# A change to a kernel

A Trainium2 kernel in Tile. Each change is traced through the code before it is run; then its result is given, and at the end why.

## The inputs

From the reference program:

~~~python
D_MODEL = 2048
BATCH = 1
SEQ = 512
DEPTH = 1
N_MIXERS = 2
GRID_W = 64
NA_HEADS = 16
NA_HEAD_DIM = D_MODEL // NA_HEADS
WIN_H = 8
WIN_W = 16
ML_PROJ_FACTOR = 2
ML_INNER = ML_PROJ_FACTOR * D_MODEL
ML_HEADS = 4
ML_HEAD_DIM = ML_INNER // ML_HEADS
ML_QKV_BLOCK = 4
ML_CONV_K = 4
ML_CHUNK = 64
MLP_HIDDEN = 4 * D_MODEL
RMS_EPS = 1e-6
LN_EPS = 1e-5
kernel_name = 'hybrid_natten_mlstm_encoder'
_drawn_inputs = setup_inputs
def setup_inputs(seed: int = 0) -> dict:
    key = jax.random.key(seed)
    ks = iter(jax.random.split(key, 32))
    nrm = lambda shape, s: jax.random.normal(next(ks), shape, jnp.float32) * s
    n_a = (DEPTH + N_MIXERS - 1) // N_MIXERS
    n_m = DEPTH // N_MIXERS
    D, I, NH = D_MODEL, ML_INNER, ML_HEADS
    f_bias = jnp.tile(jnp.linspace(3.0, 6.0, NH, dtype=jnp.float32), 2)
    return {
        'x': nrm((BATCH, SEQ, D), 1.0),
        'norm_mix': 1.0 + nrm((DEPTH, D), 0.02),
        'norm_mlp': 1.0 + nrm((DEPTH, D), 0.02),
        'na_w_qkv': nrm((n_a, D, 3 * D), D ** -0.5),
        'na_q_gain': 1.0 + nrm((n_a, NA_HEAD_DIM), 0.02),
        'na_k_gain': 1.0 + nrm((n_a, NA_HEAD_DIM), 0.02),
        'na_rel_bias': nrm((n_a, NA_HEADS, 2 * WIN_H - 1, 2 * WIN_W - 1), 0.1),
        'na_w_o': nrm((n_a, D, D), D ** -0.5),
        'ml_w_up': nrm((n_m, D, 2 * I), D ** -0.5),
        'ml_conv_w': nrm((n_m, ML_CONV_K, I), ML_CONV_K ** -0.5),
        'ml_conv_b': nrm((n_m, I), 0.02),
        'ml_w_q': nrm((n_m, I // ML_QKV_BLOCK, ML_QKV_BLOCK, ML_QKV_BLOCK), ML_QKV_BLOCK ** -0.5),
        'ml_w_k': nrm((n_m, I // ML_QKV_BLOCK, ML_QKV_BLOCK, ML_QKV_BLOCK), ML_QKV_BLOCK ** -0.5),
        'ml_w_v': nrm((n_m, I // ML_QKV_BLOCK, ML_QKV_BLOCK, ML_QKV_BLOCK), ML_QKV_BLOCK ** -0.5),
        'ml_w_ig': nrm((n_m, 3 * I, 2 * NH), (3 * I) ** -0.5),
        'ml_b_ig': nrm((n_m, 2 * NH), 0.1),
        'ml_w_fg': nrm((n_m, 3 * I, 2 * NH), (3 * I) ** -0.5),
        'ml_b_fg': f_bias[None, :] + nrm((n_m, 2 * NH), 0.1),
        'ml_out_norm': 1.0 + nrm((n_m, I), 0.02),
        'ml_skip': 1.0 + nrm((n_m, I), 0.02),
        'ml_w_down': nrm((n_m, I, D), I ** -0.5),
        'mlp_w1': nrm((DEPTH, D, MLP_HIDDEN), D ** -0.5),
        'mlp_w2': nrm((DEPTH, MLP_HIDDEN, D), MLP_HIDDEN ** -0.5),
    }
def setup_inputs(seed=0):
    import zlib
    import numpy as np
    out = dict(_drawn_inputs(seed))
    spreads = {}
    factors = {'norm_mix': 8.0,
     'norm_mlp': 8.889,
     'na_q_gain': 8.0,
     'na_k_gain': 8.0,
     'na_rel_bias': 3.809}
    for name, (base, spread) in spreads.items():
        noise = np.random.default_rng([zlib.crc32(name.encode()), seed]).standard_normal(out[name].shape)
        drawn = base * np.exp(spread * noise) if base else spread * noise
        out[name] = __import__('jax').numpy.asarray(drawn.astype(out[name].dtype))
    for name, factor in factors.items():
        out[name] = (out[name] * factor).astype(out[name].dtype)
    return out
~~~

## The kernel

This version passes the check below.

~~~python
from contextlib import ExitStack
import numpy as np
import concourse.bass as bass
import concourse.tile as tile
from concourse import mybir
from concourse.masks import make_identity
from concourse._compat import with_exitstack
F32 = mybir.dt.float32
F32R = mybir.dt.float32r
BF16 = mybir.dt.bfloat16
AF = mybir.ActivationFunctionType
ALU = mybir.AluOpType
AX = mybir.AxisListType
P = 128
T = 512
D = 2048
KT = D // P
ROWS, COLS = 8, 64
HEADS = 16
WIN_W = 16
HID = 8192
NCH = HID // D
QB = 4
NG = D // T
EPS = 1e-6
SCALE = float(P) ** -0.5
NEG = -3.0e38
KEYS = ((0, 3), (0, 1), (1, 2), (2, 3))
REACH = ((0, 1), (1, 2), (2, 3), (3, 0))
SPAN = ((0, 192, 64), (64, 320, 0), (192, 448, 0), (320, 512, 0))
WARM = 8
STEP, WAIT, PAIR = 1, 5, 3
class Unit:
    def __init__(self, name, src, act, done, kind):
        self.name, self.src, self.act, self.done, self.kind = name, src, act, done, kind
        self.n = KT // 4 if kind == "narrow" else KT
        self.raw, self.parts, self.ps = {}, {}, None
        self.load, self.before, self.after, self.lag = None, None, None, 0
@with_exitstack
def natten_mlp_kernel(ctx, tc, x_t, gains, w_qkv, bias, w_o, w1, w2, out_t):
    nc = tc.nc
    const = ctx.enter_context(tc.tile_pool(name="const", bufs=1))
    act = ctx.enter_context(tc.tile_pool(name="act", bufs=KT))
    res = ctx.enter_context(tc.tile_pool(name="res", bufs=KT))
    work = ctx.enter_context(tc.tile_pool(name="work", bufs=32))
    raw = ctx.enter_context(tc.tile_pool(name="raw", bufs=5))
    hl = ctx.enter_context(tc.tile_pool(name="hl", bufs=4))
    small = ctx.enter_context(tc.tile_pool(name="small", bufs=8))
    psum = ctx.enter_context(tc.tile_pool(name="psum", bufs=8, space=bass.MemoryType.PSUM))
    def wtile(name, dt=F32):
        return work.tile([P, T], dt, tag="w", name=name)
    def bank(name):
        return psum.tile([P, T], F32, tag="b", name=name)
    def ttile(name):
        return small.tile([P, T], F32, tag="t", name=name, bufs=2)
    def pair(in_act, name):
        if in_act:
            return (act.tile([P, T], F32R, tag="h", name=f"{name}h"), act.tile([P, T], F32R, tag="l", name=f"{name}l"))
        return wtile(f"{name}h", F32R), wtile(f"{name}l", F32R)
    def split(*args, **kwargs):
        steps = split_steps(*args, **kwargs)
        while True:
            try:
                next(steps)
            except StopIteration as end:
                return end.value
    def split_steps(src, name, in_act=False, gain=None):
        h, l = pair(in_act, name)
        if gain is None:
            nc.scalar.activation(h, src, AF.Copy)
            yield STEP
            nc.vector.tensor_tensor(out=l, in0=src, in1=h.bitcast(F32), op=ALU.subtract)
        else:
            nc.scalar.activation(h, src, AF.Copy, scale=gain)
            yield STEP
            nc.vector.scalar_tensor_tensor(out=l, in0=src, scalar=gain, in1=h.bitcast(F32),
                                           op0=ALU.mult, op1=ALU.subtract)
        return h, l
    warm = const.tile([P, T], BF16, name="warm")
    nc.vector.memset(warm, 1.0)
    ps = bank("warm")
    for _ in range(WARM):
        nc.tensor.matmul(out=ps, lhsT=warm[:, :P], rhs=warm, start=True, stop=True)
    gain = const.tile([P, 2 * KT + 2], F32, name="gain")
    nc.scalar.dma_start(out=gain, in_=gains)
    g_mix, g_mlp = gain[:, :KT], gain[:, KT:2 * KT]
    g_q, g_k = gain[:, 2 * KT:2 * KT + 1], gain[:, 2 * KT + 1:]
    nc.scalar.preload_act_table_set("natural_log_exp_and_others")
    ident = const.tile([P, P], F32, name="ident")
    make_identity(nc, ident)
    ones_r = {}
    for n in (P, D):
        tmp = ttile(f"ones_{n}")
        nc.vector.memset(tmp[:, :P], 1.0 / n)
        ones_r[n] = const.tile([P, P], F32R, name=f"ones_r_{n}")
        nc.vector.tensor_copy(out=ones_r[n], in_=tmp[:, :P])
    eps = const.tile([P, 1], F32, name="eps")
    nc.vector.memset(eps, EPS)
    side = []
    pos = [0]
    def later(lag, fn):
        side.append((pos[0] + lag, fn))
    def start(steps):
        wait = next(steps, None)
        if wait is not None:
            later(wait, lambda: start(steps))
    def run_side(until):
        while True:
            due = sorted((s for s in side if s[0] <= until), key=lambda s: s[0])
            if not due:
                return
            for s in due:
                side.remove(s)
                s[1]()
    def load_raw(u, i):
        if i % 2:
            return
        t = raw.tile([P, 2, T], F32, tag="raw", name=f"w_{u.name}_{i}")
        if u.load is not None and i == 0:
            for m in range(2):
                nc.sync.dma_start(out=t[:, m], in_=u.src[m * P:(m + 1) * P])
                u.load(m)
        elif u.kind != "narrow":
            nc.sync.dma_start(out=t, in_=u.src[i * P:(i + 2) * P].rearrange("(k p) n -> p k n", p=P))
        else:
            nc.sync.dma_start(out=t.rearrange("p a (k n) -> p (a k) n", n=P),
                              in_=u.src[i * T:(i + 2) * T].rearrange("(k p) n -> p k n", p=P))
        if u.load is not None and i:
            u.load(i)
            u.load(i + 1)
        u.raw[i], u.raw[i + 1] = t[:, 0], t[:, 1]
    def split_raw(u, i, gap):
        h = hl.tile([P, T], F32R, tag="wh", name=f"wh_{u.name}_{i}")
        l = hl.tile([P, T], F32R, tag="wl", name=f"wl_{u.name}_{i}")
        s = u.raw.pop(i)
        u.parts[i] = (h, l)
        if gap:
            nc.scalar.activation(h, s, AF.Copy)
            yield gap
        else:
            nc.vector.tensor_copy(out=h, in_=s)
        nc.vector.tensor_tensor(out=l, in0=s, in1=h.bitcast(F32), op=ALU.subtract)
    def multiply(u, i):
        if u.ps is None:
            u.ps = [bank(f"mm_{u.name}_{j}") for j in range(1 if u.kind == "narrow" else 4)]
        wh, wl = u.parts.pop(i)
        ops = []
        for n in range(4):
            c = slice(n * P, (n + 1) * P)
            k, ps = (4 * i + n, u.ps[0]) if u.kind == "narrow" else (i, u.ps[n])
            ah, al = u.act[k]
            if u.kind == "tokens":
                halves = ((ah[:, c], wh), (ah[:, c], wl), (al[:, c], wh))
            else:
                halves = ((wh[:, c], ah), (wh[:, c], al), (wl[:, c], ah))
            ops += [(ps, k, m, a, b) for m, (a, b) in enumerate(halves)]
        if pos[0] == 0:
            ops.sort(key=lambda op: op[2])
        for n, (ps, k, m, a, b) in enumerate(ops):
            nc.tensor.matmul(out=ps, lhsT=a, rhs=b, start=(k == 0 and m == 0), stop=(k == KT - 1 and m == 2))
            if n % 3 == 2:
                pos[0] += 1
                if n < 11:
                    run_side(pos[0])
    def run(chunks):
        AHEAD, LOAD = 3, 9
        loaded = prepared = 0
        for n, (u, i) in enumerate(chunks):
            while loaded < min(n + LOAD + 1, len(chunks)):
                load_raw(*chunks[loaded])
                loaded += 1
            if u.before is not None and n:
                u.before(i)
            while prepared < min(n + (AHEAD if n else 1) + 1, len(chunks)):
                start(split_raw(*chunks[prepared], 0 if prepared == 0 else 2 * STEP))
                prepared += 1
            if n == 0:
                u.before(i)
            multiply(u, i)
            if u.after is not None:
                u.after(i)
            if i == u.n - 1 and u.lag:
                later(u.lag, lambda u=u: u.done(u.ps))
            elif i == u.n - 1:
                u.done(u.ps)
            run_side(pos[0])
    rstd = const.tile([P, T], F32, name="rstd")
    def inverse_rms(sq, n, name, new):
        half = P // 2
        t = ttile(f"{name}t")
        nc.scalar.activation(t[:half], sq[half:], AF.Copy)
        yield STEP
        nc.vector.tensor_tensor(out=t[:half], in0=t[:half], in1=sq[:half], op=ALU.add)
        yield STEP
        parts = new(f"{name}s", F32R)
        nc.scalar.activation(parts[:half], t[:half], AF.Copy)
        yield STEP
        nc.vector.tensor_tensor(out=parts[half:], in0=t[:half], in1=parts[:half].bitcast(F32), op=ALU.subtract)
        yield WAIT
        ms = bank(f"ms_{name}")
        nc.tensor.matmul(out=ms, lhsT=ones_r[n], rhs=parts, start=True, stop=True)
        yield STEP
        y, r = new(f"{name}y", F32), new(f"{name}n", F32)
        nc.scalar.activation(y, ms, AF.Ln, bias=eps)
        yield STEP
        nc.scalar.activation(y, y, AF.Exp, scale=-0.5)
        yield STEP
        nc.scalar.activation(r, y, AF.Square, scale=0.5 ** 0.5)
        yield STEP
        nc.vector.scalar_tensor_tensor(out=r, in0=ms, scalar=eps, in1=r, op0=ALU.add, op1=ALU.mult)
        yield STEP
        nc.vector.scalar_tensor_tensor(out=r, in0=r, scalar=-1.5, in1=y, op0=ALU.add, op1=ALU.mult)
        yield STEP
        return r, y
    xa, xt = [], {}
    sq_sum = const.tile([P, T], F32, name="sq_sum")
    r_mix = const.tile([P, QB], F32, name="r_mix")
    def load_x(k):
        xt[k] = wtile(f"x_{k}")
        nc.sync.dma_start(out=xt[k], in_=x_t[k * P:(k + 1) * P])
    def enter_x(k):
        xa.append(split(xt[k], f"x{k}", in_act=True, gain=g_mix[:, k:k + 1]))
    def add_square(k, total, src, sq):
        nc.scalar.activation(sq if k else total, src, AF.Square)
        if k:
            nc.gpsimd.tensor_tensor(out=total, in0=total, in1=sq, op=ALU.add)
    def norm_x():
        r, _ = yield from inverse_rms(sq_sum, D, "x", wtile)
        nc.scalar.activation(rstd, r, AF.Copy, scale=-1.0)
        ps = bank("r_mix")
        for j in range(QB):
            nc.tensor.transpose(out=ps[:, j * P:(j + 1) * P], in_=rstd[:, j * P:(j + 1) * P], identity=ident)
        nc.vector.tensor_copy(out=r_mix, in_=ps[:, ::P])
    oa = [None] * HEADS
    heads_out = []
    vs = {}
    bts = {}
    def enter_head(h):
        oa[h] = split(heads_out[h], f"oa_{h}", in_act=True)
    def load_bias(h):
        if h < HEADS:
            bts[h] = wtile(f"bt_{h}")
            nc.sync.dma_start(out=bts[h], in_=bias[h])
    def v_done(g):
        def done(ps):
            vs[g] = [split(ps[j], f"v{g}_{j}", gain=r_mix[:, j:j + 1]) for j in range(QB)]
        return done
    class Head:
        def __init__(self, h):
            self.h = h
            self.p = {}
        def normed(self, which, gain, ps):
            name = f"{which}{self.h}"
            q = wtile(f"{name}r")
            nc.vector.tensor_tensor(out=q, in0=ps[0], in1=rstd, op=ALU.mult)
            yield STEP
            sq = ttile(f"{name}q")
            nc.scalar.activation(sq, q, AF.Square)
            yield STEP
            r, y = yield from inverse_rms(sq, P, name, wtile)
            cut = 64 if which == "q" else 0
            for dst, src in ((slice(cut, T), slice(0, T - cut)), (slice(0, cut), slice(T - cut, T))):
                if src.start < T:
                    nc.vector.scalar_tensor_tensor(out=y[:, dst], in0=q[:, src], scalar=gain, in1=r[:, src],
                                                   op0=ALU.mult, op1=ALU.mult)
            yield STEP
            return (yield from split_steps(y, name))
        def query(self, ps):
            self.q = yield from self.normed("q", g_q, ps)
        def attend(self, ps):
            h = self.h
            load_bias(h + 1)
            self.k = yield from self.normed("k", g_k, ps)
            yield WAIT
            start(self.scores(0))
            yield PAIR
            yield from self.scores(1)
            yield WAIT
            pt = []
            for n in range(2):
                ps = bank(f"pt_{h}_{n}")
                for i, tile_ in enumerate((2 * n, 2 * n + 1)):
                    for m, b in enumerate(REACH[tile_]):
                        key = KEYS[b].index(tile_) * P
                        nc.tensor.transpose(out=ps[:, (2 * i + m) * P:(2 * i + m + 1) * P],
                                            in_=self.p[b][:, key:key + P], identity=ident)
                pt.append(ps)
            yield STEP
            for n in range(2):
                ph, pl = yield from split_steps(pt[n], f"p{h}_{n}")
                pt += [(ph[:, :256], pl[:, :256]), (ph[:, 256:], pl[:, 256:])]
            yield WAIT
            o = bank(f"o_{h}")
            c = slice((h % 4) * P, (h % 4 + 1) * P)
            for n, (ph, pl) in enumerate(pt[2:]):
                vh, vl = (z[:, c] for z in vs[h // 4][n])
                q0, q1, off = SPAN[n]
                ph, pl, dst = ph[:, off:off + q1 - q0], pl[:, off:off + q1 - q0], o[:, q0:q1]
                for m, (a, b) in enumerate(((vh, ph), (vh, pl), (vl, ph))):
                    nc.tensor.matmul(out=dst, lhsT=a, rhs=b, start=(n + m == 0), stop=(n == 3 and m == 2),
                                     skip_group_check=True)
            yield STEP
            r = res.tile([P, T], F32, tag="r", name=f"at_{h}")
            nc.scalar.activation(r, o, AF.Copy)
            heads_out.append(r)
            if h == HEADS - 1:
                enter_head(h)
        def scores(self, n):
            h = self.h
            s = bank(f"s_{h}_{n}")
            for i in range(2):
                b = 2 * n + i
                q = [z[:, b * P:(b + 1) * P] for z in self.q]
                if b == 0:
                    k = [z.rearrange("p (n m) -> p n m", m=P)[:, 0::3, :] for z in self.k]
                else:
                    k = [z[:, (b - 1) * P:(b + 1) * P] for z in self.k]
                o = s[:, i * 256:(i + 1) * 256]
                nc.tensor.matmul(out=o, lhsT=q[0], rhs=k[0], start=True, stop=False)
                nc.tensor.matmul(out=o, lhsT=q[0], rhs=k[1], start=False, stop=False)
                nc.tensor.matmul(out=o, lhsT=q[1], rhs=k[0], start=False, stop=True)
            yield STEP
            t = wtile(f"t_{h}_{n}")
            halves = [t[:, i * 256:(i + 1) * 256] for i in range(2)]
            if n == 0:
                nc.vector.scalar_tensor_tensor(out=t, in0=s, scalar=SCALE, in1=bts[h], op0=ALU.mult, op1=ALU.add)
            else:
                bt = bts.pop(h)
                for i in range(2):
                    nc.vector.scalar_tensor_tensor(out=halves[i], in0=s[:, i * 256:(i + 1) * 256], scalar=SCALE,
                                                   in1=bt[:, 256:], op0=ALU.mult, op1=ALU.add)
            yield STEP
            st = small.tile([P, 6], F32, tag="st", name=f"st_{h}_{n}")
            nc.vector.tensor_reduce(out=st[:, 0:2], in_=t.rearrange("p (b k) -> p b k", b=2), axis=AX.X, op=ALU.max,
                                    negate=True)
            yield STEP
            for i in range(2):
                nc.scalar.activation(halves[i], halves[i], AF.Exp, bias=st[:, i:i + 1], accum_out=st[:, 2 + i:3 + i])
            yield STEP
            nc.vector.reciprocal(out=st[:, 4:6], in_=st[:, 2:4])
            for i in range(2):
                nc.vector.tensor_scalar(out=halves[i], in0=halves[i], scalar1=st[:, 4 + i:5 + i], scalar2=None,
                                        op0=ALU.mult)
                self.p[2 * n + i] = halves[i]
    def run_on(steps):
        return lambda ps: start(steps(ps))
    units = []
    for g in range(NG):
        u = Unit(f"v{g}", w_qkv[:, 2 * D + g * T:2 * D + (g + 1) * T], xa, v_done(g), "tokens")
        units.append(u)
        for h in range(4 * g, 4 * g + 4):
            hd = Head(h)
            units.append(Unit(f"q{h}", w_qkv[:, h * P:(h + 1) * P], xa, run_on(hd.query), "narrow"))
            units.append(Unit(f"k{h}", w_qkv[:, D + h * P:D + (h + 1) * P], xa, run_on(hd.attend), "narrow"))
    def enter_ahead(i):
        for k in ((0, 1) if i == 0 else (i + 1,) if i + 1 < KT else ()):
            enter_x(k)
        if i == KT // 2:
            load_bias(0)
    def squares(i):
        add_square(i, sq_sum, xt[i], xt[i])
        if i == KT - 1:
            start(norm_x())
    units[0].after = squares
    units[0].load, units[0].lag = load_x, 12 * STEP + WAIT + 2
    units[0].before = enter_ahead
    units[-1].after = lambda i: later(2, lambda: enter_head(i))
    acc, xb = [], []
    def load_residual(g):
        def before(i):
            if g == 0 and i + 4 < HEADS - 1:
                enter_head(i + 4)
            if i == 0:
                for f in range(4 * g, 4 * g + 4):
                    acc.append(res.tile([P, T], F32, tag="r", name=f"acc_{f}"))
                    nc.sync.dma_start(out=acc[f], in_=x_t[f * P:(f + 1) * P])
        return before
    def o_done(g):
        def done(ps):
            for f in range(4 * g, 4 * g + 4):
                nc.vector.tensor_tensor(out=acc[f], in0=ps[f % 4], in1=acc[f], op=ALU.add)
                xb.append(split(acc[f], f"a{f}", gain=g_mlp[:, f:f + 1]))
                add_square(f, sq_sum, acc[f], ttile(f"asq_{f}") if f else None)
            if g == NG - 1:
                start(norm_a())
        return done
    def norm_a():
        yield 8
        r, _ = yield from inverse_rms(sq_sum, D, "a", lambda name, dt: act.tile([P, T], dt, tag="h", name=name))
        nc.scalar.activation(rstd, r, AF.Copy, scale=-1.0)
    for g in range(NG):
        u = Unit(f"o{g}", w_o[:, g * T:(g + 1) * T], oa, o_done(g), "wide")
        u.before = load_residual(g)
        units.append(u)
    ha = {}
    def h_done(c):
        def done(ps):
            for s in ps:
                z = ttile(f"z_{c}_{len(ha[c])}")
                nc.vector.scalar_tensor_tensor(out=z, in0=s, scalar=0.0, in1=rstd, op0=ALU.max, op1=ALU.mult)
                nc.scalar.activation(z, z, AF.Square)
                ha[c].append(split(z, f"ha_{c}_{len(ha[c])}", in_act=True))
        return done
    def y_done(c, f0):
        def done(ps):
            for f, s in enumerate(ps, f0):
                nc.vector.tensor_tensor(out=acc[f], in0=acc[f], in1=s, op=ALU.add)
                if c == NCH - 1:
                    nc.sync.dma_start(out=out_t[f * P:(f + 1) * P], in_=acc[f])
        def last(ps):
            f = KT - 1
            for i, queue in enumerate((nc.sync, nc.scalar)):
                half = slice(i * 256, (i + 1) * 256)
                nc.vector.tensor_tensor(out=acc[f][:, half], in0=acc[f][:, half], in1=ps[0][:, half], op=ALU.add)
                queue.dma_start(out=out_t[f * P:(f + 1) * P, half], in_=acc[f][:, half])
        if c == NCH - 1 and f0 == KT - 1:
            return last
        return done
    for c in range(NCH):
        ha[c] = []
        for g in range(NG):
            col = c * D + g * T
            units.append(Unit(f"h{c}_{g}", w1[:, col:col + T], xb, h_done(c), "wide"))
        rows = slice(c * D, (c + 1) * D)
        for g in range(NG):
            if c == NCH - 1 and g == NG - 1:
                for f in range(4 * g, 4 * g + 4):
                    units.append(Unit(f"y{c}_{g}_{f}", w2[rows, f * P:(f + 1) * P], ha[c], y_done(c, f), "narrow"))
            else:
                units.append(Unit(f"y{c}_{g}", w2[rows, g * T:(g + 1) * T], ha[c], y_done(c, 4 * g), "wide"))
    run([(u, i) for u in units for i in range(u.n)])
    run_side(1 << 30)
def kernel(**inputs):
    import concourse.bacc as bacc
    from concourse.bass_utils import run_bass_kernel_spmd
    a = {k: np.asarray(v) for k, v in inputs.items()}
    rb = a["na_rel_bias"][0]
    bias = np.full((HEADS, P, 2 * 2 * P), NEG, np.float32)
    r = np.arange(ROWS)[:, None, None]
    i = np.arange(ROWS)[None, None, :]
    u = np.arange(WIN_W)[None, :, None]
    for cl in range(WIN_W):
        rows = slice(cl * ROWS, (cl + 1) * ROWS)
        first, off = (u - cl + 7, P) if cl < 8 else (u - (cl - 8) + 15, 0)
        bias[:, rows, off:off + P] = rb[:, i - r + 7 + 0 * u, first + 0 * (i + r)].reshape(HEADS, ROWS, P)
        off = 2 * P + cl * ROWS
        bias[:, rows, off:off + P] = rb[:, i - r + 7 + 0 * u, u + 7 + 0 * (i + r)].reshape(HEADS, ROWS, P)
    ins = {
        "x_t": a["x"].reshape(ROWS, COLS, D).transpose(2, 1, 0).reshape(D, T),
        "gains": np.concatenate([a["norm_mix"].reshape(KT, P), a["norm_mlp"].reshape(KT, P),
                                 a["na_q_gain"].reshape(1, P), a["na_k_gain"].reshape(1, P)]).T,
        "w_qkv": a["na_w_qkv"][0],
        "bias": bias,
        "w_o": a["na_w_o"][0],
        "w1": a["mlp_w1"][0],
        "w2": a["mlp_w2"][0],
    }
    nc = bacc.Bacc("TRN2", target_bir_lowering=False, num_devices=1)
    arrays, args = {}, []
    for name, v in ins.items():
        v = np.ascontiguousarray(v)
        arrays[f"in_{name}"] = v
        args.append(nc.dram_tensor(f"in_{name}", v.shape, mybir.dt.from_np(v.dtype), kind="ExternalInput").ap())
    out = nc.dram_tensor("out_0", (D, T), F32, kind="ExternalOutput").ap()
    with tile.TileContext(nc) as tc:
        natten_mlp_kernel(tc, *args, out)
    res = run_bass_kernel_spmd(nc, [arrays], core_ids=[0])
    y = res.results[0]["out_0"].reshape(D, COLS, ROWS).transpose(2, 1, 0)
    return np.ascontiguousarray(y).reshape(a["x"].shape)
~~~

## The check

Each version is built for the chip and then run in the instruction-level simulator with its race detector on. The run must end, and the outputs must be finite and agree with the reference within bounds. A version can fail by a data race, a semaphore race, a deadlock, NaN or inf, wrong values, a read of memory that it has not written, or a refusal by the build. The simulator fills memory that was never written with NaN and refuses most reads of bytes that still belong to an earlier tile. Tile gives a tile its slot at its first write; tiles of one tag take their slots in the order in which the code first writes them, while other ready work may be reordered; a deadlock over slots is found when the kernel is built.

## Change 1, to the kernel above

~~~diff
--- before.py
+++ after.py
@@ -25,6 +25,9 @@
 EPS = 1e-6
 SCALE = float(P) ** -0.5
 NEG = -3.0e38
+HALF = T // 2
+NB = KT // 4
+TILES, RAWS, HLS = 73, 6, 3
 KEYS = ((0, 3), (0, 1), (1, 2), (2, 3))
 REACH = ((0, 1), (1, 2), (2, 3), (3, 0))
 SPAN = ((0, 192, 64), (64, 320, 0), (192, 448, 0), (320, 512, 0))
@@ -36,26 +39,38 @@
         self.n = KT // 4 if kind == "narrow" else KT
         self.raw, self.parts, self.ps = {}, {}, None
         self.load, self.before, self.after, self.lag = None, None, None, 0
+class Pair:
+    FIRST, SECOND = (1, 5, 6, 4), (2, 3, 7)
+    BANK = {1: "x", 2: "x", 5: "z", 3: "z", 6: "y", 7: "y", 4: "w"}
+    QUARTER = {1: (0, 0), 5: (0, 1), 6: (1, 1), 4: (1, 0), 2: (1, 0), 3: (1, 1), 7: (0, 1)}
+    CHAIN = {5: 1, 6: 5, 4: 6, 7: 3}
+    def __init__(self, name, w, row, col, comb, take):
+        self.name, self.w, self.row, self.col, self.comb, self.take = name, w, row, col, comb, take
+        self.raw, self.parts, self.banks, self.after = {}, {}, {}, None
+        self.t, self.u, self.p4, self.p5 = {}, {}, {}, {}
+    def chunks(self):
+        return [(self, (m, b)) for stage in (self.FIRST, self.SECOND) for b in range(NB) for m in stage]
+    def quarter(self, m, b):
+        r, c = self.QUARTER[m]
+        r, c = self.row + (4 * b + 2 * r) * P, self.col + c * T
+        return self.w[r:r + 2 * P, c:c + T].rearrange("(k p) n -> p k n", p=P)
 @with_exitstack
 def natten_mlp_kernel(ctx, tc, x_t, gains, w_qkv, bias, w_o, w1, w2, out_t):
     nc = tc.nc
     const = ctx.enter_context(tc.tile_pool(name="const", bufs=1))
-    act = ctx.enter_context(tc.tile_pool(name="act", bufs=KT))
-    res = ctx.enter_context(tc.tile_pool(name="res", bufs=KT))
-    work = ctx.enter_context(tc.tile_pool(name="work", bufs=32))
-    raw = ctx.enter_context(tc.tile_pool(name="raw", bufs=5))
-    hl = ctx.enter_context(tc.tile_pool(name="hl", bufs=4))
+    tiles = ctx.enter_context(tc.tile_pool(name="tiles", bufs=TILES))
+    raw = ctx.enter_context(tc.tile_pool(name="raw", bufs=RAWS))
+    hl = ctx.enter_context(tc.tile_pool(name="hl", bufs=HLS))
+    dram = ctx.enter_context(tc.tile_pool(name="dram", bufs=1, space=bass.MemoryType.DRAM))
     small = ctx.enter_context(tc.tile_pool(name="small", bufs=8))
     psum = ctx.enter_context(tc.tile_pool(name="psum", bufs=8, space=bass.MemoryType.PSUM))
     def wtile(name, dt=F32):
-        return work.tile([P, T], dt, tag="w", name=name)
+        return tiles.tile([P, T], dt, tag="w", name=name)
     def bank(name):
         return psum.tile([P, T], F32, tag="b", name=name)
     def ttile(name):
-        return small.tile([P, T], F32, tag="t", name=name, bufs=2)
-    def pair(in_act, name):
-        if in_act:
-            return (act.tile([P, T], F32R, tag="h", name=f"{name}h"), act.tile([P, T], F32R, tag="l", name=f"{name}l"))
+        return wtile(name)
+    def pair(name):
         return wtile(f"{name}h", F32R), wtile(f"{name}l", F32R)
     def split(*args, **kwargs):
         steps = split_steps(*args, **kwargs)
@@ -64,8 +79,8 @@
                 next(steps)
             except StopIteration as end:
                 return end.value
-    def split_steps(src, name, in_act=False, gain=None):
-        h, l = pair(in_act, name)
+    def split_steps(src, name, gain=None):
+        h, l = pair(name)
         if gain is None:
             nc.scalar.activation(h, src, AF.Copy)
             yield STEP
@@ -113,6 +128,10 @@
                 side.remove(s)
                 s[1]()
     def load_raw(u, i):
+        if isinstance(u, Pair):
+            t = u.raw[i] = raw.tile([P, 2, T], F32, tag="raw", name=f"w_{u.name}_{i[0]}")
+            nc.sync.dma_start(out=t, in_=u.quarter(*i))
+            return
         if i % 2:
             return
         t = raw.tile([P, 2, T], F32, tag="raw", name=f"w_{u.name}_{i}")
@@ -128,18 +147,79 @@
         if u.load is not None and i:
             u.load(i)
             u.load(i + 1)
-        u.raw[i], u.raw[i + 1] = t[:, 0], t[:, 1]
-    def split_raw(u, i, gap):
-        h = hl.tile([P, T], F32R, tag="wh", name=f"wh_{u.name}_{i}")
-        l = hl.tile([P, T], F32R, tag="wl", name=f"wl_{u.name}_{i}")
-        s = u.raw.pop(i)
-        u.parts[i] = (h, l)
-        if gap:
+        u.raw[i] = t
+    def split_raw(u, i, first):
+        if not isinstance(u, Pair) and i % 2:
+            return
+        name = f"{u.name}_{i[0] if isinstance(u, Pair) else i}"
+        s = u.raw[i]
+        if isinstance(u, Pair):
+            m, b = i
+            if m in u.CHAIN:
+                nc.vector.tensor_tensor(out=s, in0=s, in1=u.raw[u.CHAIN[m], b], op=ALU.add)
+                yield STEP
+        h = hl.tile([P, 2, T], F32R, tag="wh", name=f"wh_{name}")
+        l = hl.tile([P, 2, T], F32R, tag="wl", name=f"wl_{name}")
+        if isinstance(u, Pair):
+            u.parts[i] = (h, l)
+        else:
+            u.parts[i], u.parts[i + 1] = (h[:, 0], l[:, 0]), (h[:, 1], l[:, 1])
+        if first:
+            nc.vector.tensor_copy(out=h[:, 0], in_=s[:, 0])
+            nc.vector.tensor_tensor(out=l[:, 0], in0=s[:, 0], in1=h[:, 0].bitcast(F32), op=ALU.subtract)
+            nc.scalar.activation(h[:, 1], s[:, 1], AF.Copy)
+            nc.vector.tensor_tensor(out=l[:, 1], in0=s[:, 1], in1=h[:, 1].bitcast(F32), op=ALU.subtract)
+        else:
             nc.scalar.activation(h, s, AF.Copy)
-            yield gap
-        else:
-            nc.vector.tensor_copy(out=h, in_=s)
-        nc.vector.tensor_tensor(out=l, in0=s, in1=h.bitcast(F32), op=ALU.subtract)
+            yield 2 * STEP
+            nc.vector.tensor_tensor(out=l, in0=s, in1=h.bitcast(F32), op=ALU.subtract)
+    def multiply_pair(u, i):
+        m, b = i
+        x = u.BANK[m]
+        if x not in u.banks:
+            u.banks[x] = [bank(f"{x}_{u.name}_{j}") for j in range(2)]
+        wh, wl = u.parts.pop(i)
+        ah, al = u.comb[b][m]
+        for k in range(2):
+            for j in range(2):
+                c = slice(k * HALF + j * P, k * HALF + (j + 1) * P)
+                for n, (a, w) in enumerate(((ah, wh), (ah, wl), (al, wh))):
+                    nc.tensor.matmul(out=u.banks[x][j], lhsT=a[:, c], rhs=w[:, k],
+                                     start=(m in u.FIRST and b + k + n == 0), stop=(b == NB - 1 and k == 1 and n == 2),
+                                     skip_group_check=True)
+                pos[0] += 1
+                if 2 * k + j < 3:
+                    run_side(pos[0])
+        if b == NB - 1:
+            start(evict(u, m))
+        if u.after is not None:
+            u.after(m, b)
+        run_side(pos[0])
+    def evict(u, m):
+        x, n = u.banks[u.BANK[m]], u.name
+        for j in range(2):
+            if m == 1:
+                u.t[j] = wtile(f"t_{n}_{j}")
+                nc.scalar.activation(u.t[j], x[j], AF.Copy)
+            elif m == 5:
+                u.p5[j] = wtile(f"p5_{n}_{j}")
+                nc.scalar.activation(u.p5[j], x[j], AF.Copy, scale=-1.0)
+            elif m == 6:
+                u.u[j] = wtile(f"u_{n}_{j}")
+                nc.vector.tensor_tensor(out=u.u[j], in0=x[j], in1=u.t[j], op=ALU.subtract)
+            elif m == 4:
+                u.p4[j] = wtile(f"p4_{n}_{j}")
+                nc.scalar.activation(u.p4[j], x[j], AF.Copy)
+            elif m == 2:
+                u.take(j, 0, x[j], None)
+            elif m == 3:
+                u.take(j, 1, x[j], u.u.pop(j))
+            else:
+                v = u.t.pop(j)
+                nc.vector.tensor_tensor(out=v, in0=x[j], in1=v, op=ALU.subtract)
+                u.take(2 + j, 0, u.p4.pop(j), v)
+                u.take(2 + j, 1, u.p5.pop(j), v, ALU.subtract)
+            yield STEP
     def multiply(u, i):
         if u.ps is None:
             u.ps = [bank(f"mm_{u.name}_{j}") for j in range(1 if u.kind == "narrow" else 4)]
@@ -163,17 +243,20 @@
                 if n < 11:
                     run_side(pos[0])
     def run(chunks):
-        AHEAD, LOAD = 3, 9
         loaded = prepared = 0
         for n, (u, i) in enumerate(chunks):
-            while loaded < min(n + LOAD + 1, len(chunks)):
+            while loaded < len(chunks) and loaded <= n + (4 if isinstance(chunks[loaded][0], Pair) else 9):
                 load_raw(*chunks[loaded])
                 loaded += 1
-            if u.before is not None and n:
+            if not isinstance(u, Pair) and u.before is not None and n:
                 u.before(i)
-            while prepared < min(n + (AHEAD if n else 1) + 1, len(chunks)):
-                start(split_raw(*chunks[prepared], 0 if prepared == 0 else 2 * STEP))
+            while prepared < len(chunks) and prepared <= n + (
+                    1 if n == 0 else 2 if isinstance(chunks[prepared][0], Pair) else 3):
+                start(split_raw(*chunks[prepared], prepared == 0))
                 prepared += 1
+            if isinstance(u, Pair):
+                multiply_pair(u, i)
+                continue
             if n == 0:
                 u.before(i)
             multiply(u, i)
@@ -184,7 +267,7 @@
             elif i == u.n - 1:
                 u.done(u.ps)
             run_side(pos[0])
-    rstd = const.tile([P, T], F32, name="rstd")
+    rstd = wtile("rstd")
     def inverse_rms(sq, n, name, new):
         half = P // 2
         t = ttile(f"{name}t")
@@ -213,13 +296,13 @@
         yield STEP
         return r, y
     xa, xt = [], {}
-    sq_sum = const.tile([P, T], F32, name="sq_sum")
+    sq_sum = wtile("sq_sum")
     r_mix = const.tile([P, QB], F32, name="r_mix")
     def load_x(k):
         xt[k] = wtile(f"x_{k}")
         nc.sync.dma_start(out=xt[k], in_=x_t[k * P:(k + 1) * P])
     def enter_x(k):
-        xa.append(split(xt[k], f"x{k}", in_act=True, gain=g_mix[:, k:k + 1]))
+        xa.append(split(xt[k], f"x{k}", gain=g_mix[:, k:k + 1]))
     def add_square(k, total, src, sq):
         nc.scalar.activation(sq if k else total, src, AF.Square)
         if k:
@@ -236,7 +319,7 @@
     vs = {}
     bts = {}
     def enter_head(h):
-        oa[h] = split(heads_out[h], f"oa_{h}", in_act=True)
+        oa[h] = split(heads_out[h], f"oa_{h}")
     def load_bias(h):
         if h < HEADS:
             bts[h] = wtile(f"bt_{h}")
@@ -300,7 +383,7 @@
                     nc.tensor.matmul(out=dst, lhsT=a, rhs=b, start=(n + m == 0), stop=(n == 3 and m == 2),
                                      skip_group_check=True)
             yield STEP
-            r = res.tile([P, T], F32, tag="r", name=f"at_{h}")
+            r = wtile(f"at_{h}")
             nc.scalar.activation(r, o, AF.Copy)
             heads_out.append(r)
             if h == HEADS - 1:
@@ -365,70 +448,196 @@
     units[0].load, units[0].lag = load_x, 12 * STEP + WAIT + 2
     units[0].before = enter_ahead
     units[-1].after = lambda i: later(2, lambda: enter_head(i))
-    acc, xb = [], []
+    acc = []
+    x1_t = [dram.tile([T, T], F32, name=f"x1_{g}", tag=f"x1_{g}") for g in range(NG)]
+    xc = [{} for _ in range(NB)]
+    sq_a = wtile("sq_a")
+    def parts_of(dst, m, src, name):
+        h, l = pair(name)
+        view = lambda z: z.rearrange("p (k n) -> p k n", k=2)
+        nc.scalar.activation(view(h), src, AF.Copy)
+        yield STEP
+        nc.vector.tensor_tensor(out=view(l), in0=src, in1=view(h).bitcast(F32), op=ALU.subtract)
+        dst[m] = (h, l)
+        yield STEP
+    def left_sides(dst, xa_, xb_, name, first, second, held):
+        a11, a21, a12, a22 = (z[:, :, c:c + HALF] for z in (xa_, xb_) for c in (0, HALF))
+        def new(what):
+            return wtile(f"{what}_{name}").rearrange("p (k n) -> p k n", k=2)
+        if first:
+            s1, s2, s4 = new("s1"), new("s2"), new("s4")
+            nc.vector.tensor_tensor(out=s1, in0=a22, in1=a21, op=ALU.subtract)
+            yield STEP
+            yield from parts_of(dst, 1, a11, f"a1_{name}")
+            nc.vector.tensor_tensor(out=s2, in0=a11, in1=s1, op=ALU.subtract)
+            yield STEP
+            yield from parts_of(dst, 5, s1, f"a5_{name}")
+            nc.vector.tensor_tensor(out=s4, in0=a12, in1=s2, op=ALU.subtract)
+            yield STEP
+            yield from parts_of(dst, 6, s2, f"a6_{name}")
+            yield from parts_of(dst, 4, a22, f"a4_{name}")
+            held[name] = s4
+        if second:
+            yield from parts_of(dst, 2, a12, f"a2_{name}")
+            s3 = new("s3")
+            nc.vector.scalar_tensor_tensor(out=s3, in0=a11, scalar=-1.0, in1=a21, op0=ALU.mult, op1=ALU.subtract)
+            yield from parts_of(dst, 3, held.pop(name), f"a3_{name}")
+            yield from parts_of(dst, 7, s3, f"a7_{name}")
     def load_residual(g):
         def before(i):
             if g == 0 and i + 4 < HEADS - 1:
                 enter_head(i + 4)
             if i == 0:
                 for f in range(4 * g, 4 * g + 4):
-                    acc.append(res.tile([P, T], F32, tag="r", name=f"acc_{f}"))
+                    acc.append(wtile(f"acc_{f}"))
                     nc.sync.dma_start(out=acc[f], in_=x_t[f * P:(f + 1) * P])
         return before
+    def two(name):
+        return raw.tile([P, 2, T], F32, tag="two", name=name, bufs=2)
+    def enter_acc(g):
+        yield (36 if g == 2 else 0) + STEP
+        xa_, xb_ = two(f"xa_{g}"), two(f"xb_{g}")
+        for i, dst in enumerate((xa_[:, 0], xa_[:, 1], xb_[:, 0], xb_[:, 1])):
+            f = 4 * g + i
+            nc.scalar.activation(dst, acc[f], AF.Copy, scale=g_mlp[:, f:f + 1])
+            yield STEP
+        yield from left_sides(xc[g], xa_, xb_, f"x{g}", True, True, {})
     def o_done(g):
         def done(ps):
-            for f in range(4 * g, 4 * g + 4):
-                nc.vector.tensor_tensor(out=acc[f], in0=ps[f % 4], in1=acc[f], op=ALU.add)
-                xb.append(split(acc[f], f"a{f}", gain=g_mlp[:, f:f + 1]))
-                add_square(f, sq_sum, acc[f], ttile(f"asq_{f}") if f else None)
-            if g == NG - 1:
-                start(norm_a())
+            for i, f in enumerate(range(4 * g, 4 * g + 4)):
+                nc.vector.tensor_tensor(out=acc[f], in0=ps[i], in1=acc[f], op=ALU.add)
+                nc.gpsimd.dma_start(out=x1_t[g][i * P:(i + 1) * P], in_=acc[f])
+                add_square(f, sq_a, acc[f], ttile(f"asq_{f}") if f else None)
+            start(enter_acc(g))
         return done
+    r_a = const.tile([P, QB], F32, name="r_a")
     def norm_a():
-        yield 8
-        r, _ = yield from inverse_rms(sq_sum, D, "a", lambda name, dt: act.tile([P, T], dt, tag="h", name=name))
-        nc.scalar.activation(rstd, r, AF.Copy, scale=-1.0)
+        r, _ = yield from inverse_rms(sq_a, D, "a", wtile)
+        ps = bank("r_a")
+        for j in range(QB):
+            nc.tensor.transpose(out=ps[:, j * P:(j + 1) * P], in_=r[:, j * P:(j + 1) * P], identity=ident)
+        yield STEP
+        nc.vector.tensor_scalar(out=r_a, in0=ps[:, ::P], scalar1=-1.0, scalar2=None, op0=ALU.mult)
     for g in range(NG):
         u = Unit(f"o{g}", w_o[:, g * T:(g + 1) * T], oa, o_done(g), "wide")
         u.before = load_residual(g)
         units.append(u)
-    ha = {}
-    def h_done(c):
-        def done(ps):
-            for s in ps:
-                z = ttile(f"z_{c}_{len(ha[c])}")
-                nc.vector.scalar_tensor_tensor(out=z, in0=s, scalar=0.0, in1=rstd, op0=ALU.max, op1=ALU.mult)
-                nc.scalar.activation(z, z, AF.Square)
-                ha[c].append(split(z, f"ha_{c}_{len(ha[c])}", in_act=True))
-        return done
-    def y_done(c, f0):
-        def done(ps):
-            for f, s in enumerate(ps, f0):
-                nc.vector.tensor_tensor(out=acc[f], in0=acc[f], in1=s, op=ALU.add)
-                if c == NCH - 1:
-                    nc.sync.dma_start(out=out_t[f * P:(f + 1) * P], in_=acc[f])
-        def last(ps):
-            f = KT - 1
-            for i, queue in enumerate((nc.sync, nc.scalar)):
-                half = slice(i * 256, (i + 1) * 256)
-                nc.vector.tensor_tensor(out=acc[f][:, half], in0=acc[f][:, half], in1=ps[0][:, half], op=ALU.add)
-                queue.dma_start(out=out_t[f * P:(f + 1) * P, half], in_=acc[f][:, half])
-        if c == NCH - 1 and f0 == KT - 1:
-            return last
-        return done
+    chunks = [(u, i) for u in units for i in range(u.n)]
+    FP = HID // (2 * T)
+    z_t = [dram.tile([2 * T, T], F32, name=f"z_{i}", tag=f"z_{i}") for i in range(FP)]
+    y_sum = {(c, n): dram.tile([P, T], F32, name=f"y_{c}_{n}", tag=f"y_{c}_{n}") for c in range(QB) for n in range(NG)}
+    windows = []
+    def turned(src, out, name, func, dst):
+        def task():
+            ps = bank(name)
+            for j in range(4):
+                nc.tensor.transpose(out=ps[:, j * P:(j + 1) * P], in_=src(j), identity=ident)
+            def leave():
+                t = wtile(f"{name}s")
+                nc.scalar.activation(t, ps, func)
+                nc.gpsimd.dma_start(out=dst, in_=t)
+            later(STEP, leave)
+        return task
+    def take_hidden(p):
+        zs = {}
+        def take(c, half, src, add, op=ALU.add):
+            if add is None:
+                t = wtile(f"z_{p}_{c}_{half}")
+            else:
+                t = add if half and c < 2 else src
+                if c < 2:
+                    nc.vector.tensor_tensor(out=t, in0=src, in1=add, op=op)
+                else:
+                    nc.vector.tensor_tensor(out=t, in0=src, in1=add, op=op)
+                src = t
+            nc.scalar.activation(t, src, AF.Relu, scale=r_a[:, c:c + 1])
+            zs[c, half] = t
+            if len(zs) == 8:
+                for n in range(8):
+                    cols = slice((n % 4) * P, (n % 4 + 1) * P)
+                    windows.append(turned(lambda j, n=n, cols=cols: zs[j, n // 4][:, cols], None, f"zt_{p}_{n}",
+                                          AF.Square, z_t[p][n * P:(n + 1) * P]))
+        return take
+    def turn_residual(g):
+        xs = []
+        for i in range(4):
+            xs.append(wtile(f"x1_{g}_{i}"))
+            nc.sync.dma_start(out=xs[i], in_=x1_t[g][i * P:(i + 1) * P])
+        for c in range(QB):
+            windows.append(turned(lambda j, c=c: xs[j][:, c * P:(c + 1) * P], None, f"x1t_{g}_{c}", AF.Copy,
+                                  y_sum[c, g]))
+    def take_out(p, last):
+        ys = {}
+        def prefetch():
+            for c in range(QB):
+                for half in range(2):
+                    ys[c, half] = wtile(f"ys_{p}_{c}_{half}")
+                    nc.sync.dma_start(out=ys[c, half], in_=y_sum[c, 2 * p + half])
+        def take(c, half, src, add, op=ALU.add):
+            rows, cols = slice(c * P, (c + 1) * P), slice((2 * p + half) * T, (2 * p + half + 1) * T)
+            if add is None:
+                if last:
+                    t = ys[c, half]
+                    nc.vector.tensor_tensor(out=t, in0=src, in1=t, op=ALU.add)
+                else:
+                    t = wtile(f"c_{p}_{c}_{half}")
+                    nc.scalar.activation(t, src, AF.Copy)
+            else:
+                t = add if half and c < 2 else src
+                nc.vector.tensor_tensor(out=t, in0=src, in1=add, op=op)
+                if last:
+                    nc.vector.tensor_tensor(out=t, in0=t, in1=ys[c, half], op=ALU.add)
+            if last:
+                nc.sync.dma_start(out=out_t[rows, cols], in_=t)
+            else:
+                nc.gpsimd.dma_start(out=y_sum[c, 2 * p + half], in_=t, accum_op=ALU.add)
+        return take, prefetch
+    def window():
+        if windows:
+            windows.pop(0)()
+    def pass_on(dst, block):
+        held, two_ = {}, {}
+        def after(m, b):
+            name = f"z{block}_{b}"
+            if m in (1, 2):
+                two_[b] = two(f"xa_{name}_{m}"), two(f"xb_{name}_{m}")
+                for i, t in enumerate(two_[b]):
+                    row = (4 * b + 2 * i) * P
+                    src = z_t[2 * block + row // (2 * T)][row % (2 * T):row % (2 * T) + 2 * P]
+                    nc.sync.dma_start(out=t, in_=src.rearrange("(k p) n -> p k n", p=P))
+            elif m in (4, 7):
+                start(left_sides(dst[b], *two_[b], name, m == 4, m == 7, held))
+        return after
+    pairs, comb = [], xc
+    for p in range(FP):
+        u = Pair(f"h{p}", w1, 0, 2 * p * T, comb, take_hidden(p))
+        pairs.append(u)
+    zc = [[{} for _ in range(NB)] for _ in range(NCH)]
     for c in range(NCH):
-        ha[c] = []
-        for g in range(NG):
-            col = c * D + g * T
-            units.append(Unit(f"h{c}_{g}", w1[:, col:col + T], xb, h_done(c), "wide"))
-        rows = slice(c * D, (c + 1) * D)
-        for g in range(NG):
-            if c == NCH - 1 and g == NG - 1:
-                for f in range(4 * g, 4 * g + 4):
-                    units.append(Unit(f"y{c}_{g}_{f}", w2[rows, f * P:(f + 1) * P], ha[c], y_done(c, f), "narrow"))
-            else:
-                units.append(Unit(f"y{c}_{g}", w2[rows, g * T:(g + 1) * T], ha[c], y_done(c, 4 * g), "wide"))
-    run([(u, i) for u in units for i in range(u.n)])
+        for p in range(2):
+            take, prefetch = take_out(p, c == NCH - 1)
+            u = Pair(f"y{c}_{p}", w2, c * D, 2 * p * T, zc[c], take)
+            u.prefetch = prefetch if c == NCH - 1 else None
+            pairs.append(u)
+    for n, u in enumerate(pairs):
+        hand = None
+        if n >= FP - 1 and (n - FP + 1) % 2 == 0 and n < len(pairs) - 1:
+            block = (n - FP + 1) // 2
+            hand = pass_on(zc[block], block)
+        def after(m, b, n=n, u=u, hand=hand):
+            if m == 1 and b == 0 and 1 <= n <= NG:
+                later(STEP, lambda: turn_residual(n - 1))
+            if m in u.SECOND:
+                if n == 0 and m == 2 and b == 0:
+                    start(norm_a())
+                window()
+            if m == 4 and b == NB - 1 and n >= FP and u.prefetch is not None:
+                u.prefetch()
+            if hand is not None:
+                hand(m, b)
+        u.after = after
+        chunks += u.chunks()
+    run(chunks)
     run_side(1 << 30)
 def kernel(**inputs):
     import concourse.bacc as bacc
@@ -461,9 +670,9 @@
         v = np.ascontiguousarray(v)
         arrays[f"in_{name}"] = v
         args.append(nc.dram_tensor(f"in_{name}", v.shape, mybir.dt.from_np(v.dtype), kind="ExternalInput").ap())
-    out = nc.dram_tensor("out_0", (D, T), F32, kind="ExternalOutput").ap()
+    out = nc.dram_tensor("out_0", (T, D), F32, kind="ExternalOutput").ap()
     with tile.TileContext(nc) as tc:
         natten_mlp_kernel(tc, *args, out)
     res = run_bass_kernel_spmd(nc, [arrays], core_ids=[0])
-    y = res.results[0]["out_0"].reshape(D, COLS, ROWS).transpose(2, 1, 0)
+    y = res.results[0]["out_0"].reshape(COLS, ROWS, D).transpose(1, 0, 2)
     return np.ascontiguousarray(y).reshape(a["x"].shape)
~~~

### Trace

1. Hunks in order.
- Constants: `TILES, RAWS, HLS = 73, 6, 3`, `HALF = 256`, `NB = 4`.
- `Pair`: seven-product block multiply, with maps to banks x, z, y, w, to weight quarters and to a running chain of sums.
- Pools: `act`, `res`, `work` and the `t` tag become one tag `w` of 73 tiles of 2 KiB. `raw` gets 6 slots of 4 KiB, `hl` 3+3 of 4 KiB, and a DRAM pool is new.
- `load_raw`, `split_raw`: double-width tiles, with an in-place chain add for pairs.
- `multiply_pair`, `evict`: eight PSUM banks per pair.
- `run`: look-ahead of 4 loads and 2 splits for pairs.
- `rstd`, `sq_sum`, heads and acc move to tag `w`.
- `left_sides`, `enter_acc`, `norm_a`: left combinations in `xc`, token scale in `r_a`.
- `take_hidden`, `turn_residual`, `take_out`, `pass_on`, `windows`: transposes and DRAM spill. The output becomes (T, D).

2. Does the algebra hold? The left sides are s1=a22-a21, s2=a11-s1, s4=a12-s2, s3=-a11-a21. The weights are B11, then B11+B12, then +B22, then +B21 for m=1,5,6,4, and B21, B22, B12+B22 for m=2,3,7. Bank x ends as P1+P2 = C11. For C12, (P5+P3)+(P6-P1) leaves A11B12+A12B22. With v=P6+P7-P1 = A21B11-A22(B11+B12+B22), P4+v = A21B11+A22B21, and -P5-v = A21B12+A22B22. All four are right.

3. Do the PSUM flags hold? `start=(m in u.FIRST and b + k + n == 0)` fires once per bank. m=2, 3, 7 then add with the bits still set, as the Trainium skill's PSUM page allows after a synchronised mid-group read. m=1, 5, 6 are evicted before the second stage writes x, z, y. Sound.

4. Is SBUF within the limit? 73*2048=149504; raw 6*4096=24576; tag `two` 2*4096=8192; hl 6*4096=24576. That makes 206848. Constants: warm 1024, gain 160 padded, ident 512, ones 1024, and eps, r_mix, r_a 32 each, giving 2816. `st` takes 8*32=256. The total is 209920 against about 208 KiB, so it fits with about 2,900 bytes left, which is room for one more tile of 2 KiB and no more.

5. Do raw and hl rotate? For pairs, the load of chunk q is issued at n=q-4 into the slot of q-6. That tile's last readers are its own split and the chain add of q-5, both started by n=q-7, so the slot frees. For hl, chunks n, n+1 and n+2 hold three tiles. In a unit, chunk n odd prepares n+3, which again makes three. Both close.

6. Is `r_a` written before its first read? `norm_a` starts after m=2, b=0 of h0, and its yields sum to about 15 positions. The first `take` comes after m=2, b=3, which is 36 positions later. It closes there.

7. Are the tag `w` slots enough in the older phases? In the late heads xa holds 32, heads about 14, vs 8, rstd 1 and temporaries about 12, which is near 67. In o3, oa 32, xc[0] and xc[1] 28, acc of two groups 8, sq_a and a square make about 70. The 36-position delay for g=2 lets o3 release oa tiles first. Neither shows a block.

8. How many are live during h0..h7? `parts_of` always takes `h, l = pair(name)`, so one b has 7*2=14 tiles and four b have 56. Every `h` pair is given `comb = xc`, so all 56 stay live until h7's last products.

9. What does one pair leave behind? `take_hidden` keeps `zs[c, half] = t` for eight keys. m=2 makes two new tiles, m=3 reuses the two u tiles, and m=7 reuses p4 (half 0) and p5 (half 1). That is eight distinct tiles. Their readers are the `turned` tasks, and those run only from `window()` under `if m in u.SECOND`. So through the whole FIRST stage of h1 the eight tiles of h0 stay live: 56+8=64.

10. What is added in h1's FIRST stage? After m=1, b=0, `later(STEP, lambda: turn_residual(n - 1))` runs for n=1. It executes `xs.append(wtile(...))` and a load four times, giving 68. Their readers are also windows, queued behind the eight z windows. At b=3 the evictions write in code order: t0, t1 (70), p5_0, p5_1 (72), u0 (73), then u1, p4_0, p4_1. u1 would be the 74th live tile.

11. Can a slot free before u1? The t tiles are read last at m=7. p5 and u wait for takes in the second stage. xc waits for later products. zs half 0 needs windows 0 to 3, and xs needs windows 8 to 11. So only a window transpose can start a release.

12. Can windows run early by reordering? A window needs `bank(name)`, the same PSUM tag of eight slots. h1 holds x, z, y and w, two each, all eight. The w banks are released by the m=4 evictions, which write p4_0 and p4_1 in tag `w`. Those first writes come after u1's in code order, so they wait behind it. The y banks are read by the u evictions and reused by m=7, so they stay held. x and z are held for m=2 and m=3: the final evictions of x, for m=2, need new `z_1_..` tiles, also later in the tag's order, and the last products into z, for m=3, need hl slots that the m=7 weights hold until y1 is read by u1's eviction. No bank frees, so no transpose can be issued.

13. The cycle is therefore: u1 waits for a tag `w` slot; that slot waits for transposes of zs; the transposes wait for a w bank; that bank waits for p4, which waits behind u1. Could xs be delayed past u1? They share the tag, and their first writes come earlier in code, so their slots go first. FIRST needs 56+8+8=72, which with xs is 76 against 73.

14. Remaining places. The DRAM accumulations `accum_op=ALU.add` go out on gpsimd, as the Trainium skill's DMA page requires for accumulation, and each follows the plain write of the same DRAM tile, a dependency Tile tracks. `tensor_tensor` with a PSUM source always has its other input in SBUF. Transposes read SBUF tiles. The host reshape (COLS, ROWS, D) matches token order col*8+row. No earlier failure shows.

15. Weighing: the arithmetic and the new operands look right. The one fault is the slot demand in h1, which is fixed by code order and does not depend on timing: 74 tiles wanted of 73, with the release behind the blocked evictions. Since slots are settled at build, the forecast is that the build reports a deadlock over tag `w` before any simulation. The remaining doubt lies in the live count.

Verdict before the run: it deadlocks (chance of passing: 12 in 100).

### Result

The version deadlocked.

~~~text
DeadlockException: Deadlock detected!
Tile u_h1_1_7386 (needed by I-7387, InstTensorTensor from kernel.py::209) is waiting for a slot of tag 'w' of pool 'tiles' (bufs=73); all of that tag's slots are held by a1_x0h_5551, a1_x0l_5552, a1_x1h_5865, a1_x1l_5866, a1_x2h_6307, a1_x2l_6308, a1_x3h_6491, a1_x3l_6492, a2_x0h_5605, a2_x0l_5606, a2_x1h_5919, a2_x1l_5920, a2_x2h_6361, a2_x2l_6362, a2_x3h_6557, a2_x3l_6558, a3_x0h_5617, a3_x0l_5618, a3_x1h_5931, a3_x1l_5932, a3_x2h_6375, a3_x2l_6376, a3_x3h_6575, a3_x3l_6576, a4_x0h_5595, a4_x0l_5596, a4_x1h_5909, a4_x1l_5910, a4_x2h_6351, a4_x2l_6352, a4_x3h_6546, a4_x3l_6547, a5_x0h_5565, a [cut]
Tile zt_0_0_7421 (needed by I-7422, InstMatmult from kernel.py::534) is waiting for a slot of tag 'b' of pool 'psum' (bufs=8); all of that tag's slots are held by w_h1_0_7144, w_h1_1_7145, x_h1_0_7069, x_h1_1_7070, y_h1_0_7126, y_h1_1_7127, z_h1_0_7095, z_h1_1_7096.
Tile wh_h1_2_7586 (needed by I-7588, InstActivation from kernel.py::173) is waiting for a slot of tag 'wh' of pool 'hl' (bufs=3); all of that tag's slots are held by wh_h1_7_7408, wh_h1_7_7487, wh_h1_7_7566.
Tile w_h2_4_7695 (needed by I-7696, InstDMACopy from kernel.py::133) is waiting for a slot of tag 'raw' of pool 'raw' (bufs=6); all of that tag's slots are held by w_h1_2_7531, w_h1_3_7557, w_h1_7_7584, w_h2_1_7610, w_h2_5_7636, w_h2_6_7665.
If the tiles on a line above must be live at the same time, raise bufs= for their tag or give some of them another tag.
  line 674, in kernel: with tile.TileContext(nc) as tc:
~~~

## Trying a fix

Steps 9 to 13 found this: `u_h1_1_7386` waits behind 73 held tiles of tag 'w', `zt_0_0_7421` behind eight banks. The holder list is cut. The four `x1_0` tiles break the count; `turn_residual` must load them after windows 0 to 3 free four of h0's tiles.

~~~diff
--- before.py
+++ after.py
@@ -626,5 +626,5 @@
             hand = pass_on(zc[block], block)
         def after(m, b, n=n, u=u, hand=hand):
-            if m == 1 and b == 0 and 1 <= n <= NG:
+            if m == 2 and b == 2 and 1 <= n <= NG:
                 later(STEP, lambda: turn_residual(n - 1))
             if m in u.SECOND:
~~~

The first stage now needs 56+8+8=72 of 73, so `p4` frees the w banks. When the residual loads, half 0 of the earlier hidden tiles is gone: 56+4+8+4=72, plus one transposed tile. Its windows still fit the last four chunks. In h7 the demand exceeds 73 briefly, but products and transposes that need no new 'w' tile free slots. That tight count, and wrong values that the deadlock hid, are the main risks. Chance of passing: 66 in 100.

The patched version passed the check.

The run confirms that loading `x1` later ends the deadlock and that the arithmetic the deadlock hid agrees with the reference in the simulator; it was not run on a chip. The h7 count above 73 was reasoned, not shown. "must load them after windows 0 to 3" is too strong: tag `two`, idle in h1 to h4, could also hold them. The patch cures the fault, giving up the `x1` loads' overlap with the first stages of h1 to h4.

## Why change 1 failed

The deciding rule is Tile's: tiles of one tag get slots in the code order of their first writes, so a release that needs a later tile of that tag cannot free a slot for an earlier one. Up to u1 the first stage must therefore fit without any release by a transpose. In the earlier kernel `act`, `res`, `work` and the `t` tag had separate slots, and no tile of its MLP waited on a transpose for its release.

On a chip. The build stops while the instructions are being ordered, so no program exists and nothing reaches a chip.

The trace in hindsight. Steps 8 to 13 decided it, and their count of 73 held tiles with u1 as the 74th holds.

Step 8 is false in "all 56 stay live until h7's last products": the 32 first-stage parts (four b, four products, two halves) are last read in h7's first stage. This does not touch h1.

Step 7 rested on "about" and "near" counts. The build's order got as far as h1's evictions, and the patched version, which leaves the older phases alone, passes, so no block arose there. Steps 2, 3 and 14 could be run only once the deadlock was gone; the patched version keeps their lines and passes.

To carry over. When separate pools are merged into one tag, add up the live tiles at each stage, including results whose readers are deferred to a later stage. Then check whether those readers need a PSUM bank that only a later write of the same tag can free.
